# Final RMSNorm and output stage rewritten: on-chip transposes to token-major rows, per-token scaling, and a Sqrt-based inverse root; lambda scratch moved to a shared tag

A Trainium2 kernel in Tile, reviewed for correctness before it was run.

## The reference

~~~python
import math
import jax, jax.numpy as jnp
from jax import lax
import numpy as np
D_MODEL = 1024
BATCH = 1
SEQ = 256
DEPTH = 2
DEC_BATCH = 1
DEC_SEQ = 32
PAST_LEN = 512
CHUNK = 64
QBLK = 128
D_MIX = D_MODEL
A_WIDTH = D_MIX // 2
A_HEAD_DIM = 64
A_HEADS = A_WIDTH // (2 * A_HEAD_DIM)
A_VDIM = 2 * A_HEAD_DIM
ATTN_SCALE = A_HEAD_DIM ** -0.5
B_WIDTH = D_MIX // 4
POOL_WINDOWS = (2, 4, 8, 16)
N_POOL_GROUPS = len(POOL_WINDOWS)
POOL_GROUP = B_WIDTH // N_POOL_GROUPS
POOL_HIST = max(POOL_WINDOWS) - 1
C_WIDTH = D_MIX // 4
CONV_W = 3
D_FF = 2816
ROPE_THETA = 10000.0
EPS = 1e-6
NEG_INF = -1e30
D_IN = 3 * A_WIDTH + B_WIDTH + 3 * C_WIDTH
SPLITS = [A_WIDTH, 2 * A_WIDTH, 3 * A_WIDTH, 3 * A_WIDTH + B_WIDTH,
          3 * A_WIDTH + B_WIDTH + C_WIDTH, 3 * A_WIDTH + B_WIDTH + 2 * C_WIDTH]
kernel_name = 'hybrid_stream_diffattn_pool_conv_step'
F32 = jnp.float32
def rmsnorm(x, g):
    xf = x.astype(F32)
    y = xf * lax.rsqrt(jnp.mean(xf * xf, axis=-1, keepdims=True) + EPS)
    return (y * g.astype(F32)).astype(x.dtype)
def swiglu(x, wg, wu, wd):
    return (jax.nn.silu(x @ wg) * (x @ wu)) @ wd
def rope(x, pos):
    half = A_HEAD_DIM // 2
    inv = jnp.power(ROPE_THETA, -jnp.arange(half, dtype=F32) / half)
    ang = pos.astype(F32)[:, None] * inv[None, :]
    cos = jnp.cos(ang)[None, :, None, None, :]
    sin = jnp.sin(ang)[None, :, None, None, :]
    xf = x.astype(F32)
    x1, x2 = xf[..., :half], xf[..., half:]
    return jnp.concatenate([x1 * cos - x2 * sin, x2 * cos + x1 * sin], axis=-1).astype(x.dtype)
def diff_attend(q, k, v, mask, lam):
    s = jnp.einsum('bqhcd,bkhcd->bhcqk', q.astype(F32), k) * ATTN_SCALE
    if mask is not None:
        s = jnp.where(mask, s, NEG_INF)
    p = jax.nn.softmax(s, axis=-1)
    a = p[:, :, 0] - lam * p[:, :, 1]
    return jnp.einsum('bhqk,bkhe->bqhe', a, v)
def pool_mix(u_ext, pos, w_pool, scale):
    bsz, tot, _ = u_ext.shape
    t = tot - POOL_HIST
    uf = u_ext.astype(F32)
    cs = jnp.concatenate([jnp.zeros((bsz, 1, B_WIDTH), F32), jnp.cumsum(uf, axis=1)], axis=1)
    cur = uf[:, POOL_HIST:]
    outs = []
    for gi, w in enumerate(POOL_WINDOWS):
        lo, hi = gi * POOL_GROUP, (gi + 1) * POOL_GROUP
        wsum = cs[:, POOL_HIST + 1:, lo:hi] - cs[:, POOL_HIST + 1 - w:POOL_HIST + 1 - w + t, lo:hi]
        cnt = jnp.minimum(pos + 1, w).astype(F32)[None, :, None]
        outs.append(wsum / cnt - cur[..., lo:hi])
    d = jnp.stack(outs, axis=2)
    y = jnp.einsum('btgc,gce->btge', d, w_pool.astype(F32)).reshape(bsz, t, B_WIDTH)
    return (y * scale.astype(F32)).astype(u_ext.dtype)
def short_conv(v_ext, w):
    t = v_ext.shape[1] - (CONV_W - 1)
    y = w[0] * v_ext[:, 0:t]
    for j in range(1, CONV_W):
        y = y + w[j] * v_ext[:, j:j + t]
    return y
def run_trunk(x, pos, cache_k, cache_v, state_pool, state_conv, p):
    bsz, t, _ = x.shape
    new_k, new_v, new_pool, new_conv = [], [], [], []
    for l in range(DEPTH):
        h = rmsnorm(x, p['norm_ffn1'][l])
        x = x + 0.5 * swiglu(h, p['ffn1_gate'][l], p['ffn1_up'][l], p['ffn1_down'][l])
        h = rmsnorm(x, p['norm_mix'][l])
        z = h @ p['w_in'][l]
        q, k, v, u, hc, bg, cg = jnp.split(z, SPLITS, axis=-1)
        q = rope(q.reshape(bsz, t, A_HEADS, 2, A_HEAD_DIM), pos)
        k = rope(k.reshape(bsz, t, A_HEADS, 2, A_HEAD_DIM), pos)
        v = v.reshape(bsz, t, A_HEADS, A_VDIM)
        lam_init = 0.8 - 0.6 * math.exp(-0.3 * l)
        lq1, lk1 = p['lambda_q1'][l].astype(F32), p['lambda_k1'][l].astype(F32)
        lq2, lk2 = p['lambda_q2'][l].astype(F32), p['lambda_k2'][l].astype(F32)
        lam = jnp.exp(jnp.sum(lq1 * lk1)) - jnp.exp(jnp.sum(lq2 * lk2)) + lam_init
        cv = cg * hc
        if cache_k is None:
            kf, vf = k.astype(F32), v.astype(F32)
            nblk = t // QBLK
            qb = q.reshape(bsz, nblk, QBLK, A_HEADS, 2, A_HEAD_DIM).swapaxes(0, 1)
            key_chunk = jnp.arange(t) // CHUNK
            def blk(args):
                qi, bi = args
                q_chunk = (bi * QBLK + jnp.arange(QBLK)) // CHUNK
                mask = key_chunk[None, :] <= q_chunk[:, None]
                return diff_attend(qi, kf, vf, mask, lam)
            o = lax.map(blk, (qb, jnp.arange(nblk)))
            o = o.swapaxes(0, 1).reshape(bsz, t, A_HEADS, A_VDIM)
            pool_ext = jnp.concatenate([jnp.zeros((bsz, POOL_HIST, B_WIDTH), u.dtype), u], axis=1)
            conv_ext = jnp.concatenate([jnp.zeros((bsz, CONV_W - 1, C_WIDTH), cv.dtype), cv], axis=1)
        else:
            past = cache_k.shape[2]
            ck = cache_k[l].reshape(bsz, past, A_HEADS, 2, A_HEAD_DIM)
            k_all = jnp.concatenate([ck.astype(F32), k.astype(F32)], axis=1)
            v_all = jnp.concatenate([cache_v[l].astype(F32), v.astype(F32)], axis=1)
            o = diff_attend(q, k_all, v_all, None, lam)
            pool_ext = jnp.concatenate([state_pool[l].astype(u.dtype), u], axis=1)
            conv_ext = jnp.concatenate([state_conv[l].astype(cv.dtype), cv], axis=1)
        o = rmsnorm(o, p['subln'][l]) * (1.0 - lam_init)
        y_attn = o.reshape(bsz, t, A_WIDTH).astype(x.dtype)
        y_pool = pool_mix(pool_ext, pos, p['pool_w'][l], p['pool_scale'][l])
        y_conv = bg * short_conv(conv_ext, p['conv_w'][l])
        mix = jnp.concatenate([y_attn, y_pool, y_conv], axis=-1) @ p['w_out'][l]
        x = x + mix
        h = rmsnorm(x, p['norm_ffn2'][l])
        x = x + 0.5 * swiglu(h, p['ffn2_gate'][l], p['ffn2_up'][l], p['ffn2_down'][l])
        new_k.append(k.reshape(bsz, t, A_HEADS, 2 * A_HEAD_DIM))
        new_v.append(v)
        new_pool.append(pool_ext[:, -POOL_HIST:])
        new_conv.append(conv_ext[:, -(CONV_W - 1):])
    x = rmsnorm(x, p['final_norm'])
    return x, jnp.stack(new_k), jnp.stack(new_v), jnp.stack(new_pool), jnp.stack(new_conv)
def setup_inputs(seed: int = 0) -> dict:
    key = jax.random.key(seed)
    ks = jax.random.split(key, 32)
    def nrm(k, shape, s):
        return jax.random.normal(k, shape, F32) * s
    def gain(k, shape):
        return 1.0 + 0.1 * jax.random.normal(k, shape, F32)
    return {
        'x_prompt': nrm(ks[0], (BATCH, SEQ, D_MODEL), 1.0),
        'x_sample': nrm(ks[1], (DEC_BATCH, DEC_SEQ, D_MODEL), 1.0),
        'cache_k': nrm(ks[2], (DEPTH, DEC_BATCH, PAST_LEN, A_HEADS, 2 * A_HEAD_DIM), 1.0),
        'cache_v': nrm(ks[3], (DEPTH, DEC_BATCH, PAST_LEN, A_HEADS, A_VDIM), 1.0),
        'state_pool': nrm(ks[4], (DEPTH, DEC_BATCH, POOL_HIST, B_WIDTH), 1.0),
        'state_conv': nrm(ks[5], (DEPTH, DEC_BATCH, CONV_W - 1, C_WIDTH), 1.0),
        'norm_ffn1': gain(ks[6], (DEPTH, D_MODEL)),
        'ffn1_gate': nrm(ks[7], (DEPTH, D_MODEL, D_FF), D_MODEL ** -0.5),
        'ffn1_up': nrm(ks[8], (DEPTH, D_MODEL, D_FF), D_MODEL ** -0.5),
        'ffn1_down': nrm(ks[9], (DEPTH, D_FF, D_MODEL), D_FF ** -0.5),
        'norm_mix': gain(ks[10], (DEPTH, D_MODEL)),
        'w_in': nrm(ks[11], (DEPTH, D_MODEL, D_IN), D_MODEL ** -0.5),
        'lambda_q1': nrm(ks[12], (DEPTH, A_HEAD_DIM), 0.1),
        'lambda_k1': nrm(ks[13], (DEPTH, A_HEAD_DIM), 0.1),
        'lambda_q2': nrm(ks[14], (DEPTH, A_HEAD_DIM), 0.1),
        'lambda_k2': nrm(ks[15], (DEPTH, A_HEAD_DIM), 0.1),
        'subln': gain(ks[16], (DEPTH, A_VDIM)),
        'pool_w': nrm(ks[17], (DEPTH, N_POOL_GROUPS, POOL_GROUP, POOL_GROUP), POOL_GROUP ** -0.5),
        'pool_scale': gain(ks[18], (DEPTH, B_WIDTH)),
        'conv_w': nrm(ks[19], (DEPTH, CONV_W, C_WIDTH), CONV_W ** -0.5),
        'w_out': nrm(ks[20], (DEPTH, D_MIX, D_MODEL), D_MIX ** -0.5),
        'norm_ffn2': gain(ks[21], (DEPTH, D_MODEL)),
        'ffn2_gate': nrm(ks[22], (DEPTH, D_MODEL, D_FF), D_MODEL ** -0.5),
        'ffn2_up': nrm(ks[23], (DEPTH, D_MODEL, D_FF), D_MODEL ** -0.5),
        'ffn2_down': nrm(ks[24], (DEPTH, D_FF, D_MODEL), D_FF ** -0.5),
        'final_norm': gain(ks[25], (D_MODEL,)),
    }
def reference(x_prompt, x_sample, cache_k, cache_v, state_pool, state_conv,
              norm_ffn1, ffn1_gate, ffn1_up, ffn1_down, norm_mix, w_in,
              lambda_q1, lambda_k1, lambda_q2, lambda_k2, subln, pool_w, pool_scale, conv_w,
              w_out, norm_ffn2, ffn2_gate, ffn2_up, ffn2_down, final_norm):
    p = {
        'norm_ffn1': norm_ffn1, 'ffn1_gate': ffn1_gate, 'ffn1_up': ffn1_up, 'ffn1_down': ffn1_down,
        'norm_mix': norm_mix, 'w_in': w_in,
        'lambda_q1': lambda_q1, 'lambda_k1': lambda_k1, 'lambda_q2': lambda_q2, 'lambda_k2': lambda_k2,
        'subln': subln, 'pool_w': pool_w, 'pool_scale': pool_scale, 'conv_w': conv_w, 'w_out': w_out,
        'norm_ffn2': norm_ffn2, 'ffn2_gate': ffn2_gate, 'ffn2_up': ffn2_up, 'ffn2_down': ffn2_down,
        'final_norm': final_norm,
    }
    pos_prompt = jnp.arange(x_prompt.shape[1], dtype=jnp.int32)
    pos_sample = PAST_LEN + jnp.arange(x_sample.shape[1], dtype=jnp.int32)
    y_prompt, k_prompt, v_prompt, pool_prompt, conv_prompt = run_trunk(
        x_prompt, pos_prompt, None, None, None, None, p)
    y_sample, k_sample, v_sample, pool_sample, conv_sample = run_trunk(
        x_sample, pos_sample, cache_k, cache_v, state_pool, state_conv, p)
    return (y_prompt, y_sample, k_prompt, v_prompt, pool_prompt, conv_prompt,
            k_sample, v_sample, pool_sample, conv_sample)
_drawn_inputs = setup_inputs
def setup_inputs(seed=0):
    import zlib
    import numpy as np
    out = dict(_drawn_inputs(seed))
    spreads = {}
    factors = {}
    for name, (base, spread) in spreads.items():
        noise = np.random.default_rng([zlib.crc32(name.encode()), seed]).standard_normal(out[name].shape)
        drawn = base * np.exp(spread * noise) if base else spread * noise
        out[name] = __import__('jax').numpy.asarray(drawn.astype(out[name].dtype))
    for name, factor in factors.items():
        out[name] = (out[name] * factor).astype(out[name].dtype)
    return out
~~~

## The kernel before

This version passed the check below.

Parts that the change does not touch are left out, as marked.

~~~python
import math
from contextlib import ExitStack
import numpy as np
import concourse.bass as bass
import concourse.tile as tile
from concourse import mybir
from concourse.masks import make_identity
F32 = mybir.dt.float32
F32R = mybir.dt.float32r
I32 = mybir.dt.int32
AF = mybir.ActivationFunctionType
ALU = mybir.AluOpType
AX = mybir.AxisListType
ET = mybir.EngineType
PSUM = bass.MemoryType.PSUM
P = 128
D = 1024
KD = D // P
SEQ = 256
DEC = 32
T = SEQ + DEC
PAST = 512
DEPTH = 2
DFF = 2816
KF = DFF // P
H = 4
HD = 64
HIST = 15
EPS = 1e-6
NEG = -1e30
CH = 2048
WARM = 7
HEAD = 3
LATE = 5
UNIT = 2 * P
HK = T + HEAD * UNIT
RAW = KD + 2 * HK
SPLIT = 4
WINDOWS = (2, 4, 8, 16)
IN_ORDER = [0, 4, 1, 5, 8, 9, 2, 6, 10, 11, 3, 7, 14, 15, 12, 18, 13, 19, 16, 17]
NG = 7 * KD
C_SUB = NG
C_PSC = C_SUB + DEPTH
C_CW = C_PSC + 2 * DEPTH
C_SP = C_CW + 6 * DEPTH
C_SC = C_SP + 2 * DEPTH * HIST
NPAR = C_SC + 2 * DEPTH * 2
K_COS = 0
K_SIN = T
K_COR = 2 * T
K_INVW = K_COR + 32
K_UP = K_INVW + 2
NCON = K_UP + 1
R_LAM = 1 + NPAR + NCON
R_PW = R_LAM + DEPTH * 4 * HD
NREST = R_PW + DEPTH * 2 * P
def tile_step(ctx, tc, xT, head, w_gu, w_dn, w_in, w_out, rest, ck, cvp,
              yT, kT_o, vT_o, pool_o, conv_o):
    nc = tc.nc
    V, S, G, PE = nc.vector, nc.scalar, nc.gpsimd, nc.tensor
    const = ctx.enter_context(tc.tile_pool(name="const", bufs=1))
    xp = ctx.enter_context(tc.tile_pool(name="xp", bufs=1))
    raws = ctx.enter_context(tc.tile_pool(name="raws", bufs=3))
    wsp = ctx.enter_context(tc.tile_pool(name="wsp", bufs=5))
    tmp = ctx.enter_context(tc.tile_pool(name="tmp", bufs=2))
    ps_a = ctx.enter_context(tc.tile_pool(name="ps_a", bufs=4, space=PSUM))
    ps_s = ctx.enter_context(tc.tile_pool(name="ps_s", bufs=1, space=PSUM))
    ps_t = ctx.enter_context(tc.tile_pool(name="ps_t", bufs=2, space=PSUM))
# ... lines 69 to 78 left out
    def load_to(n):
        while pos[0] <= min(n, len(chunks) - 1):
            t = raws.tile([P, RAW], F32, tag="raw", name="raw")[:, 0:CH]
# ... lines 82 to 85 left out
    def split_to(n):
        while pos[1] <= min(n, len(chunks) - 1):
# ... lines 88 to 91 left out
            for a in range(2):
                wh = wsp.tile([P, 8, P], F32R, tag="wh", name="wh")
                wl = wsp.tile([P, 8, P], F32R, tag="wl", name="wl")
                src = r3[:, 8 * a:8 * a + 8, :]
                S.activation(wh, src, AF.Copy)
                V.tensor_tensor(wl, src, wh.bitcast(F32), ALU.subtract)
                pieces.append((wh, wl))
# ... lines 99 to 101 left out
    def next_chunk():
# ... lines 103 to 105 left out
        split_to(i + 1)
        return whl.pop(i)
    ones = const.tile([P, P], F32, tag="ones", name="ones")
    V.memset(ones, 1.0)
    xall = xp.tile([P, KD, T], F32, tag="x", name="xall")
    xs = [xall[:, k, :] for k in range(KD)]
    pos[0] = pos[1] = cur[0] = HEAD
    hx, hw = [], []
    def load_head(n):
        t = raws.tile([P, RAW], F32, tag="raw", name="raw")
        cuts = [KD, KD + HK, RAW]
        if n == 0:
            cuts = [0, KD + T + UNIT, KD + HK, KD + HK + T + UNIT, RAW]
        for lo, hi in zip(cuts, cuts[1:]):
            nc.sync.dma_start(t[:, lo:hi], head[n, :, lo:hi])
        if n == 0:
            G.tensor_copy(gains, t[:, 0:KD])
            g01.append(t[:, 0:2])
        for a in range(2):
            o = KD + a * HK
            hx.append(t[:, o:o + T])
            hw.append(t[:, o + T:o + HK].rearrange("p (a b) -> p a b", b=P))
    gains = const.tile([P, KD], F32, tag="gains", name="gains")
# ... lines 129 to 131 left out
    act0 = const.tile([P, 1], F32, tag="act0", name="act0")
    S.activation(act0, ones[:, 0:1], AF.Silu)
    rest_t = const.tile([P, NREST], F32, tag="rest", name="rest")
    par_t, con_t = rest_t[:, 1:1 + NPAR], rest_t[:, 1 + NPAR:1 + NPAR + NCON]
    lam_in = rest_t[:, R_LAM:R_LAM + DEPTH * 4 * HD].rearrange("p (a d) -> p a d", d=HD)
    pw_t = rest_t[:, R_PW:].rearrange("p (a d) -> p a d", d=P)
    def load_params(after):
        S.activation(rest_t[:, 0:1], after, AF.Copy)
        nc.sync.dma_start(rest_t, rest)
        S.activation(xall[:, 0, 0:1], after, AF.Copy)
        nc.sync.dma_start(xall, xT)
    def warm_up(n):
        warm = ps_a.tile([P, 512], F32, tag="acc", name="warm")
        for _ in range(n):
            PE.matmul(warm[:, 0:P], ones, ones, start=True, stop=True)
    warm_up(WARM)
    ident = const.tile([P, P], F32, tag="ident", name="ident")
    make_identity(nc, ident)
    mhalf = const.tile([P, 3], F32, tag="mhalf", name="mhalf")
    G.memset(mhalf, -0.5)
    xh = [None] * KD
    xl = [None] * KD
    ssum = [None, None]
    pss = []
    def operands(k, g):
        x, gc = (xs[k], par_t[:, g * KD + k:g * KD + k + 1]) if g else (hx[k], g01[0][:, k:k + 1] if k < 2 else gains[:, k:k + 1])
        xh[k] = xp.tile([P, T], F32R, tag=f"xh{k}", name=f"xh{k}")
        xl[k] = xp.tile([P, T], F32R, tag=f"xl{k}", name=f"xl{k}")
        if g == 0 and k < 2:
            V.tensor_scalar(xh[k], x, gc, None, ALU.mult)
        else:
            S.activation(xh[k], x, AF.Copy, scale=gc)
        V.scalar_tensor_tensor(xl[k], x, gc, xh[k].bitcast(F32), ALU.mult, ALU.subtract)
    def square(k, apart=0, x=None):
        sq = tmp.tile([P, T], F32, tag=("ssum" if k == 0 else "sq"), name="sq")
        S.activation(sq, xs[k] if x is None else x, AF.Square)
        if k == 0 or apart:
            ssum[apart] = sq
        else:
            V.tensor_tensor(ssum[0], ssum[0], sq, ALU.add)
    TB = ((0, 0, P), (P, 0, P), (T - P, SEQ - T + P, DEC))
    def stats_a():
        ps = ps_t.tile([P, 512], F32, tag="tp", name="ps_ss")
        for b, (t0, _, _) in enumerate(TB):
            PE.matmul(ps[:, b:b + 1], ssum[0][:, t0:t0 + P], ones[:, 0:1], start=True, stop=True)
        a = tmp.tile([P, 3], F32, tag="rs_a", name="rs_a")
        V.tensor_scalar(a, ps[:, 0:3], 1.0 / D, EPS, ALU.mult, ALU.add)
        return diag(a, False)
    def stats_last(part, pss):
        for b, (t0, _, _) in enumerate(TB):
            PE.matmul(pss[b][:, 0:1], ssum[part][:, t0:t0 + P], ones[:, 0:1], start=part == 0, stop=part == 1)
        if part == 0:
            return None
        a = tmp.tile([P, 3], F32, tag="rs_a", name="rs_a")
        for b in range(3):
            V.tensor_scalar(a[:, b:b + 1], pss[b][:, 0:1], 1.0 / D, EPS, ALU.mult, ALU.add)
        return diag(a, True)
    def diag(a, fast):
        r = tmp.tile([P, 3], F32, tag="rs_r", name="rs_r")
        G.tensor_tensor(r, a, mhalf, ALU.pow)
        dg = tmp.tile([P, T], F32, tag="rs_d", name="rs_d", bufs=1)
        for b, (_, o, n) in enumerate(TB):
            if fast and b == 1:
                S.activation(dg[:, b * P:b * P + n], ident[:, o:o + n], AF.Copy, scale=r[:, b:b + 1])
            else:
                V.tensor_scalar(dg[:, b * P:b * P + n], ident[:, o:o + n], r[:, b:b + 1], None, ALU.mult)
        return dg
    def stats_b(dg, sbuf=True):
        ps = ps_t.tile([P, 512], F32, tag="tp", name="ps_r")
        PE.matmul(ps[:, :T], ones, dg, start=True, stop=True)
        if not sbuf:
            return ps[:, :T], None
        R = tmp.tile([P, T], F32, tag="R", name="R")
        V.tensor_copy(R, ps[:, :T])
        return ps[:, :T], R
    def stats_wide():
        ps = ps_t.tile([P, 512], F32, tag="tp", name="ps_w")
        PE.matmul(ps[:, :T], ones, ssum[0], start=True, stop=True)
        a = tmp.tile([P, T], F32, tag="rs_d", name="rs_w", bufs=1)
        V.tensor_scalar(a, ps[:, :T], 1.0 / D, EPS, ALU.mult, ALU.add)
        sh = tmp.tile([P, T], I32, tag="rs_u", name="rs_u", bufs=1)
        V.tensor_scalar(sh, a.bitcast(I32), 1, None, ALU.logical_shift_right)
        y = tmp.tile([P, T], I32, tag="rs_y", name="rs_y", bufs=1)
        V.tensor_scalar(y, sh, -1.0, float(0x5f3759df), ALU.mult, ALU.add)
        w, u = y.bitcast(F32), sh.bitcast(F32)
        for it in range(3):
# ... lines 218 to 220 left out
        R = tmp.tile([P, T], F32, tag="R", name="R")
        V.tensor_scalar(R, w, -0.125, None, ALU.mult)
        return R
    def mm3(acc, w, b, mh, ml, first, last):
        wh, wl = w[b // 8]
        b = b % 8
        PE.matmul(acc, wh[:, b, :], mh, start=first, stop=False)
        PE.matmul(acc, wl[:, b, :], mh, start=False, stop=False)
        PE.matmul(acc, wh[:, b, :], ml, start=False, stop=last)
    def acc_tile():
        return ps_a.tile([P, 512], F32, tag="acc", name="acc")
    nlam = const.tile([P, DEPTH], F32, tag="nlam", name="nlam")
    gsub = const.tile([P, DEPTH], F32, tag="gsub", name="gsub")
    lam_s = const.tile([P, DEPTH * 2], F32, tag="lam_s", name="lam_s")
    def lambda_sums():
        lp = const.tile([P, DEPTH * 2, HD], F32, tag="lam_p", name="lam_p")
        la = lam_in.rearrange("o (a b) d -> o a b d", b=2)
        V.tensor_tensor(lp, la[:, :, 0, :], la[:, :, 1, :], ALU.mult)
        V.tensor_reduce(lam_s, lp, AX.X, ALU.add)
        for l in range(DEPTH):
            li = 0.8 - 0.6 * math.exp(-0.3 * l)
            V.tensor_scalar(gsub[:, l:l + 1], par_t[:, C_SUB + l:C_SUB + l + 1], 1.0 - li, None, ALU.mult)
    def lambdas():
        le = const.tile([P, DEPTH, 2], F32, tag="lam_e", name="lam_e")
        nc.scalar.activation(le.rearrange("p a b -> p (a b)"), lam_s, AF.Exp)
        V.tensor_tensor(nlam, le[:, :, 1], le[:, :, 0], ALU.subtract)
        for l in range(DEPTH):
            li = 0.8 - 0.6 * math.exp(-0.3 * l)
            V.tensor_scalar(nlam[:, l:l + 1], nlam[:, l:l + 1], -li, None, ALU.add)
    def first_tiles(hp):
        a6 = [acc_tile()[:, :T] for _ in range(4)]
        sc = ps_s.tile([P, 2, 512], F32, tag="sc", name="sc")
        a6 += [sc[:, 0, :T], sc[:, 1, :T]]
        pieces = []
        def split(k, a, b):
            if a == 0:
                pieces.append(tuple(wsp.tile([P, 8, P], F32R, tag=t, name=t) for t in ("wh", "wl")))
            wh, wl = pieces[k]
            sl = slice(a, b)
            S.activation(wh[:, sl, :], hw[k][:, sl, :], AF.Copy)
            V.tensor_tensor(wl[:, sl, :], hw[k][:, sl, :], wh[:, sl, :].bitcast(F32), ALU.subtract)
        def part(k, j, t):
            wh, wl = pieces[k]
            w, x = ((wh, xh), (wh, xl), (wl, xh))[t]
            for q in range(2):
                PE.matmul(a6[2 * j + q], w[:, 2 * j + q, :], x[k], start=k == 0 and t == 0,
                          stop=k == KD - 1 and t == 2)
        with tc.manual_schedule(engines={ET.Activation, ET.DVE, ET.SP}):
            for k in range(KD):
                if k == 3:
                    load_head(3)
                if k < 2:
                    operands(k, 0)
                    split(k, 0, 2)
                    split(k, 2, 6)
                else:
                    split(k, 0, 6)
                    operands(k, 0)
                if k > 0:
                    square(k - 1, 0, hx[k - 1])
                if k < 2:
                    for js in ((0,), (1, 2)):
                        for t in range(2):
                            for j in js:
                                part(k, j, t)
                    for j in range(HEAD):
                        part(k, j, 2)
                elif k < LATE:
                    for j in range(HEAD):
                        for t in range(3):
                            part(k, j, t)
            square(KD - 1, 0, hx[KD - 1])
            load_to(HEAD + 2)
            split_to(HEAD)
            early = []
            for j in range(HEAD):
                for k in range(LATE, KD):
                    for t in range(3):
                        part(k, j, t)
                out = [hp.tile([P, T], F32, tag=f"e{2 * j + q}", name="early") for q in range(2)]
                for q in range(2):
                    S.activation(out[q], a6[2 * j + q], AF.Copy)
                early.append((j, out))
        return early
    def ffn(g_next, first, last):
        with tc.tile_pool(name="hp", bufs=1) as hp:
            R = None
            hh = [hp.tile([P, T], F32R, tag=f"hh{j}", name=f"hh{j}") for j in range(KF)]
            hl = [hp.tile([P, T], F32R, tag=f"hl{j}", name=f"hl{j}") for j in range(KF)]
            def evac(j, a2):
                ag, au = a2
                t1 = tmp.tile([P, T], F32, tag="t1", name="t1")
                V.tensor_tensor(t1, ag[:, :T], R, ALU.mult)
                t2 = tmp.tile([P, T], F32, tag="t2", name="t2")
                V.tensor_tensor(t2, au[:, :T], R, ALU.mult)
                S.activation(t1, t1, AF.Silu)
                h = t2
                V.tensor_tensor(h, t1, t2, ALU.mult)
                S.activation(hh[j], h, AF.Copy)
                V.tensor_tensor(hl[j], h, hh[j].bitcast(F32), ALU.subtract)
            early = []
            if first:
                early = first_tiles(hp)
            for j in range(HEAD if first else 0, KF):
                w = next_chunk()
                if first and j == 8:
                    load_params(hh[j - 3][:, 0:1].bitcast(F32))
                if first and j == 16:
                    lambda_sums()
                if j == 2:
                    sc = ps_s.tile([P, 2, 512], F32, tag="sc", name="sc")
                    a2 = [sc[:, 0, :], sc[:, 1, :]]
                else:
                    a2 = [acc_tile() for _ in range(2)]
                for k in range(KD):
                    for q in range(2):
                        mm3(a2[q][:, :T], w, 2 * k + q, xh[k], xl[k], k == 0, k == KD - 1)
                    if not first and (j, k) == (0, 4):
                        R = stats_wide()
                    if first and (j, k) == (HEAD, 0):
                        dg = stats_a()
                    if first and (j, k) == (HEAD, 3):
                        R = stats_b(dg)[1]
                        for e in early:
                            evac(*e)
                        early = []
                if j < 2:
                    early.append((j, a2))
                    continue
# ... lines 350 to 352 left out
                evac(j, a2)
            w = None
            for m in range(KD):
                acc = acc_tile()
                for k in range(KF):
                    b = m * KF + k
                    if b % 16 == 0:
                        w = next_chunk()
                    mm3(acc[:, :T], w, b % 16, hh[k], hl[k], k == 0, k == KF - 1)
                    if last and b == KD * KF - 8:
                        sc = ps_s.tile([P, 2, 512], F32, tag="sc", name="sc")
                        pss.extend([sc[:, 0, :], sc[:, 1, :], ps_t.tile([P, 512], F32, tag="tp", name="ps_l")])
                        stats_last(0, pss)
                V.scalar_tensor_tensor(xs[m], acc[:, :T], 0.5, xs[m], ALU.mult, ALU.add)
                if not last:
                    operands(m, g_next)
                square(m, int(last and m == KD - 1))
                if last:
                    S.activation(yg[:, m, :], xs[m], AF.Copy, scale=par_t[:, 6 * KD + m:6 * KD + m + 1])
    def mixer(l, g_next):
        with tc.tile_pool(name="mp", bufs=1) as mp, tc.tile_pool(name="mt", bufs=2) as mt, \
                tc.manual_schedule(engines={ET.Activation, ET.DVE, ET.Pool}):
            kts = mp.tile([P, H, PAST + DEC], F32, tag="kts", name="kts")
            cvt = mp.tile([P, 4, H * P], F32, tag="cvt", name="cvt")
            vtk = mp.tile([P, 2, H * P], F32, tag="vtk", name="vtk")
            vsm = mp.tile([DEC, H * P], F32, tag="vsm", name="vsm")
            vcat = mp.tile([P, H, DEC], F32, tag="vcat", name="vcat")
            qT = [mp.tile([P, T], F32, tag=f"q{h}", name=f"q{h}") for h in range(H)]
            kT = [mp.tile([P, SEQ], F32, tag=f"k{h}", name=f"k{h}") for h in range(H)]
            mh = mp.tile([P, KD, T], F32R, tag="mh", name="mh")
            ml = mp.tile([P, KD, T], F32R, tag="ml", name="ml")
            cosR = mp.tile([P, T], F32, tag="cosR", name="cosR")
            sinR = mp.tile([P, T], F32, tag="sinR", name="sinR")
            es_t = mp.tile([P, 2, PAST + DEC], F32, tag="es", name="es_t")
            sms = mp.tile([P, 4], F32, tag="sms", name="sms")
            hcR = {}
            yc = {}
            R = [None]
            done = {}
            tasks = []
            clock = [0.0]
            free = {"sc": [0.0], "tp": [0.0, 0.0]}
            never = 1e9
            busy = {"act": 0.0, "dve": 0.0, "pool": 0.0}
            stage = [0.0, 0.0]
            LAG = 0.2
            MARGIN = 1.1
# ... lines 400 to 403 left out
            def start(g):
                t = [clock[0] + LAG, None, g]
                tasks.append(t)
                advance(t, t[0])
                return t
            def advance(t, at):
                stage[0] = stage[1] = at
                need = next(t[2], None)
                if need is None:
                    tasks.remove(t)
                else:
                    t[0], t[1] = stage[1] + LAG + need[0], need
            def ready_at(t):
                _, res, _, dep = t[1]
                at = t[0]
                if dep is not None:
                    at = max(at, done.get(dep, never) + LAG)
                return max(at + MARGIN, min(free[res])) if res else at
            def issue(t, at):
                _, res, cost, _ = t[1]
# ... lines 424 to 434 left out
            def poll():
                while True:
                    todo = min(((ready_at(t), n) for n, t in enumerate(tasks)), default=(never, 0))
                    if todo[0] > clock[0]:
                        return
# ... lines 440 to 454 left out
            def finish_until(keys):
# ... lines 456 to 459 left out
                clock[0] = max([clock[0]] + [done[k] for k in keys])
            def wait(res=None, cost=0.0, dep=None):
                return (0.0, res, cost, dep)
            class Costed:
# ... lines 464 to 482 left out
            V, S, G = Costed(nc.vector, "dve"), Costed(nc.scalar, "act"), Costed(nc.gpsimd, "pool")
# ... lines 484 to 488 left out
            def split_task(i):
# ... lines 490 to 492 left out
                for a in range(2):
                    wh = wsp.tile([P, 8, P], F32R, tag="wh", name="wh")
                    wl = wsp.tile([P, 8, P], F32R, tag="wl", name="wl")
# ... lines 496 to 511 left out
            def stats():
                ps = ps_t.tile([P, 512], F32, tag="tp", name="ps_ss")
                for b, (t0, _, _) in enumerate(TB):
                    PE.matmul(ps[:, b:b + 1], ssum[0][:, t0:t0 + P], ones[:, 0:1], start=True, stop=True)
                a = tmp.tile([P, 3], F32, tag="rs_a", name="rs_a")
                V.tensor_scalar(a, ps[:, 0:3], 1.0 / D, EPS, ALU.mult, ALU.add)
                r = tmp.tile([P, 3], F32, tag="rs_r", name="rs_r")
                G.tensor_tensor(r, a, mhalf, ALU.pow)
                yield wait()
                dg = tmp.tile([P, T], F32, tag="rs_d", name="rs_d", bufs=1)
# ... lines 522 to 524 left out
                ps = ps_t.tile([P, 512], F32, tag="tp", name="ps_r")
# ... lines 526 to 529 left out
                R[0] = tmp.tile([P, T], F32, tag="R", name="R")
                S.activation(R[0], ps[:, :T], AF.Copy)
            def rope(acc, h, isk):
                zw = mt.tile([P, T], F32, tag="zw", name="zw")
# ... lines 534 to 537 left out
                z = mt.tile([P, T], F32, tag="z", name="z")
# ... lines 539 to 550 left out
            def val(acc, h):
                v = mt.tile([P, SEQ], F32, tag="vT", name="vT")
# ... lines 553 to 557 left out
                tp = ps_t.tile([P, 512], F32, tag="tp", name="tpv")
# ... lines 559 to 565 left out
            def val_s():
                yield wait("tp", 0.22)
                tp = ps_t.tile([P, 512], F32, tag="tp", name="tpvs")
# ... lines 569 to 574 left out
            def attn_p(h):
                yield wait(dep=("q", h))
                yield wait("sc", 1.3, ("k", h))
                sc = ps_s.tile([P, 2, 512], F32, tag="sc", name="sc")
                for c in range(2):
# ... lines 580 to 585 left out
                nm = mt.tile([P, 4], F32, tag="nm", name="nm")
# ... lines 587 to 590 left out
                e = mt.tile([P, 2, 384], F32, tag="e", name="e")
                sm = mt.tile([P, 4], F32, tag="sm", name="sm")
# ... lines 593 to 599 left out
                fr = mt.tile([P, 2], F32, tag="fr", name="fr")
# ... lines 601 to 608 left out
                tp = ps_t.tile([P, 512], F32, tag="tp", name="tpa")
# ... lines 610 to 612 left out
                aT = mt.tile([P, 384], F32, tag="aT", name="aT")
# ... lines 614 to 617 left out
                o = ps_t.tile([P, 512], F32, tag="tp", name="o")
# ... lines 619 to 623 left out
            def finish(o, s1, n, dst, key):
                yield wait()
                on = mt.tile([P, 2, P], F32, tag="on", name="on")
                ssq = mt.tile([P, 2], F32, tag="ssq", name="ssq")
                for b in range(n):
                    S.activation(on[:, b, :], o[:, b * P:(b + 1) * P], AF.Square, accum_out=ssq[:, b:b + 1])
                t = mt.tile([P, 2], F32, tag="nf", name="nf")
# ... lines 631 to 634 left out
                f = mt.tile([P, 2], F32, tag="nf2", name="nf2")
# ... lines 636 to 641 left out
                tp = ps_t.tile([P, 512], F32, tag="tp", name="tpo")
# ... lines 643 to 654 left out
            def attn_s():
                yield wait(dep=("q", 3))
                yield wait(dep=("k", 3))
                for c in range(2):
                    yield wait("sc", 1.0)
                    sc = ps_s.tile([P, 2, 512], F32, tag="sc", name="scs")
                    r = slice(64 * c, 64 * c + 64)
# ... lines 662 to 666 left out
                    nm = mt.tile([P, 1], F32, tag="nms", name="nms")
# ... lines 668 to 674 left out
                fr = mt.tile([P, 1], F32, tag="frs", name="frs")
# ... lines 676 to 679 left out
                aT = mp.tile([P, 5, P], F32, tag="aTs", name="aTs")
                yield wait("tp", 0.87)
                tp = ps_t.tile([P, 512], F32, tag="tp", name="tps")
# ... lines 683 to 685 left out
                tp2 = ps_t.tile([P, 512], F32, tag="tp", name="tps2")
# ... lines 687 to 693 left out
                o = ps_t.tile([P, 512], F32, tag="tp", name="os")
# ... lines 695 to 701 left out
            def pool(acc, g):
                L = HIST + SEQ + HIST + DEC
                e = mt.tile([P, L], F32, tag="ext", name="ext")
# ... lines 705 to 712 left out
                w = mt.tile([P, L], F32, tag="ws", name="ws")
                w2 = mt.tile([P, L], F32, tag="ws2", name="ws2")
# ... lines 715 to 727 left out
                d = mt.tile([P, T], F32, tag="pd", name="pd")
# ... lines 729 to 734 left out
                yp = ps_t.tile([P, 512], F32, tag="tp", name="yp")
# ... lines 736 to 744 left out
            def times_R(acc, tag):
                t = mt.tile([P, T], F32, tag=tag, name=tag, bufs=1)
                V.tensor_tensor(t, acc[:, :T], R[0], ALU.mult)
                return t
            def conv(acc, g):
                L = 2 + SEQ + 2 + DEC
                e = mt.tile([P, L], F32, tag="ext", name="cext")
# ... lines 752 to 760 left out
                y = mt.tile([P, L], F32, tag="ws", name="cy")
# ... lines 762 to 768 left out
            def gate(acc, g):
# ... lines 770 to 772 left out
                m = mt.tile([P, T], F32, tag="pd", name="cm")
# ... lines 774 to 780 left out
            def after(mi, acc):
# ... lines 782 to 795 left out
                elif mi < 18:
                    start(gate(acc, mi - 16))
                else:
                    start(conv(acc, mi - 18))
            def residual(m, acc):
                V.tensor_tensor(xs[m], acc[:, :T], xs[m], ALU.add)
                yield wait()
                gc = par_t[:, g_next * KD + m:g_next * KD + m + 1]
                xh[m] = xp.tile([P, T], F32R, tag=f"xh{m}", name=f"xh{m}")
                xl[m] = xp.tile([P, T], F32R, tag=f"xl{m}", name=f"xl{m}")
                S.activation(xh[m], xs[m], AF.Copy, scale=gc)
                sq = tmp.tile([P, T], F32, tag=("ssum" if m == 0 else "sq"), name="sq")
                S.activation(sq, xs[m], AF.Square)
                yield wait()
                V.scalar_tensor_tensor(xl[m], xs[m], gc, xh[m].bitcast(F32), ALU.mult, ALU.subtract)
                if m == 0:
                    ssum[0] = sq
                else:
                    V.tensor_tensor(ssum[0], ssum[0], sq, ALU.add)
            nc.scalar.activation(act0, xl[0][:, 0:1].bitcast(F32), AF.Exp, scale=0.0)
            busy["act"] = 1.3
            w = chunk()
            a2 = [acc_tile() for _ in range(2)]
            for q in range(2):
                for k in range(KD - 1):
                    main(a2[q][:, :T], w, q * KD + k, xh[k], xl[k], k == 0, False)
                    if q == 1 and k == 2:
                        st = start(stats())
            for q in range(2):
                k = KD - 1
                main(a2[q][:, :T], w, q * KD + k, xh[k], xl[k], False, True)
            finish_task(st)
            for q in range(2):
# ... lines 829 to 831 left out
            for i in range(2, 20, 2):
                w = chunk()
                if i == 4:
                    nc.sync.dma_start(kts[:, :, 0:PAST], ck[l])
                if i == 8:
                    nc.sync.dma_start(cvt, cvp[l])
                for q in range(2):
                    acc = acc_tile()
                    for k in range(KD):
                        main(acc[:, :T], w, q * KD + k, xh[k], xl[k], k == 0, k == KD - 1)
                    after(IN_ORDER[i + q], acc)
            order = [4, 5, 0, 1, 2, 3, 6, 7]
            acc4 = [acc_tile() for _ in range(4)]
            for n in range(4):
                ks = order[2 * n:2 * n + 2]
                if n % 2 == 0:
                    w = chunk()
                finish_until([("m", k) for k in ks] + (["ms"] if 0 in ks else []))
                for q in range(4):
                    for a, k in enumerate(ks):
                        main(acc4[q][:, :T], w, (n % 2) * 8 + 2 * q + a, mh[:, k, :], ml[:, k, :],
                             k == order[0], k == order[-1])
                    if n == 3:
                        start(residual(q, acc4[q]))
            S.activation(act0, mh[:, 7, 0:1].bitcast(F32), AF.Silu, scale=0.0)
            for m in range(4, KD):
                if m % 2 == 0:
                    w = chunk()
                acc = acc_tile()
                for k in range(KD):
                    main(acc[:, :T], w, (m % 2) * KD + k, mh[:, k, :], ml[:, k, :], k == 0, k == KD - 1)
                start(residual(m, acc))
            finish_tasks()
    yg = None
    for l in range(DEPTH):
        ffn(3 * l + 1, l == 0, False)
        mixer(l, 3 * l + 2)
        if l + 1 == DEPTH:
            yp = ctx.enter_context(tc.tile_pool(name="yp", bufs=1))
            yg = yp.tile([P, KD, T], F32, tag="yg", name="yg")
        ffn(3 * l + 3, False, l + 1 == DEPTH)
    warm_up(4)
    dg = stats_last(1, pss)
    warm_up(6)
    R = stats_b(dg, False)[0]
    for n, (a, b) in enumerate(((0, 1), (1, 2), (2, 4), (4, 6), (6, 8))):
        for k in range(a, b):
            V.tensor_tensor(yg[:, k, :], yg[:, k, :], R, ALU.mult)
        (nc.scalar if n % 2 else nc.sync).dma_start(yT[:, a:b, :], yg[:, a:b, :])
_OUTS = [
    ((P, KD, T), F32),
    ((DEPTH, H, P, T), F32),
    ((DEPTH, H, P, T), F32),
    ((DEPTH, 2, 2, P, HIST), F32),
    ((DEPTH, 2, 2, P, 2), F32),
]
def _consts():
    half = HD // 2
    inv = np.power(np.float32(10000.0), -np.arange(half, dtype=np.float32) / np.float32(half)).astype(np.float32)
    pos = np.concatenate([np.arange(SEQ), PAST + np.arange(DEC)]).astype(np.float32)
    ang = (pos[None, :] * inv[:, None]).astype(np.float32).astype(np.float64)
    cos, sin = np.cos(ang).astype(np.float32), np.sin(ang).astype(np.float32)
    con = np.zeros((P, NCON), np.float32)
    for a in range(4):
        con[32 * a:32 * a + 32, K_COS:K_COS + T] = cos
        con[32 * a:32 * a + 32, K_SIN:K_SIN + T] = sin if a % 2 else -sin
    for g in range(2):
        for b in range(2):
            w = WINDOWS[2 * g + b]
            rows = slice(64 * b, 64 * b + 64)
            cnt = np.minimum(np.arange(16) + 1, w)
            con[rows, K_COR + 16 * g:K_COR + 16 * g + 16] = (w / cnt).astype(np.float32)
            con[rows, K_INVW + g] = 1.0 / w
    con[64:, K_UP] = 1.0
    return con
def _pack(i):
    i = {k: np.asarray(v) for k, v in i.items()}
    f = np.float32
    xT = np.concatenate([i['x_prompt'][0], i['x_sample'][0]], axis=0)
    xT = xT.reshape(T, KD, P).transpose(2, 1, 0)
    def gu(g, u):
        w = np.stack([g, u], axis=1).reshape(DEPTH, 2, KD, P, KF, P)
        return w.transpose(0, 4, 3, 2, 1, 5).reshape(DEPTH, KF, P, CH)
    def dn(w):
        w = w.reshape(DEPTH, KF, P, KD, P).transpose(0, 2, 3, 1, 4)
        return w.reshape(DEPTH, P, KF // 2, CH).transpose(0, 2, 1, 3)
    w_gu = np.stack([gu(i['ffn1_gate'], i['ffn1_up']), gu(i['ffn2_gate'], i['ffn2_up'])], axis=1)
    h = w_gu[0, 0, :HEAD].reshape(HEAD, P, KD, UNIT).transpose(1, 2, 0, 3).reshape(P, KD, HEAD * UNIT)
    h = np.concatenate([xT, h], axis=2).reshape(P, KD // 2, 2 * HK).transpose(1, 0, 2)
    head = np.zeros((KD // 2, P, RAW), f)
    head[:, :, KD:] = h
    head[0, :, :KD] = i['norm_ffn1'][0].reshape(KD, P).T
    w_dn = np.stack([dn(i['ffn1_down']), dn(i['ffn2_down'])], axis=1)
    w = i['w_in'].reshape(DEPTH, KD, P, 20, P).transpose(0, 3, 2, 1, 4)[:, IN_ORDER]
    w_in = w.reshape(DEPTH, 10, 2, P, KD, P).transpose(0, 1, 3, 2, 4, 5).reshape(DEPTH, 10, P, CH)
    w = i['w_out'].reshape(DEPTH, KD, P, KD, P).transpose(0, 3, 2, 1, 4)
    w1 = w[:, :4][:, :, :, [4, 5, 0, 1, 2, 3, 6, 7]].reshape(DEPTH, 4, P, 2, 2, 2, P)
    w1 = w1.transpose(0, 3, 2, 4, 1, 5, 6).reshape(DEPTH, 2, P, CH)
    w2 = w[:, 4:].reshape(DEPTH, 2, 2, P, KD, P).transpose(0, 1, 3, 2, 4, 5).reshape(DEPTH, 2, P, CH)
    w_out = np.concatenate([w1, w2], axis=1)
    cols = []
    for l in range(DEPTH):
        for n in ('norm_ffn1', 'norm_mix', 'norm_ffn2'):
            cols.append(i[n][l].reshape(KD, P).T)
    cols.append(i['final_norm'].reshape(KD, P).T)
    cols.append(i['subln'].T)
    cols.append(i['pool_scale'].reshape(DEPTH * 2, P).T)
    cols.append(i['conv_w'].reshape(DEPTH * 6, P).T)
    cols.append(i['state_pool'][:, 0].reshape(DEPTH, HIST, 2, P).transpose(3, 0, 2, 1).reshape(P, -1))
    cols.append(i['state_conv'][:, 0].reshape(DEPTH, 2, 2, P).transpose(3, 0, 2, 1).reshape(P, -1))
    par = np.concatenate(cols, axis=1)
    lamv = np.stack([np.stack([i['lambda_q1'], i['lambda_k1']], 1),
                     np.stack([i['lambda_q2'], i['lambda_k2']], 1)], 1).reshape(1, DEPTH * 4, HD)
    lamv = np.broadcast_to(lamv, (P, DEPTH * 4, HD))
    ck = i['cache_k'][:, 0].transpose(0, 3, 2, 1)
    cv = i['cache_v'][:, 0].reshape(DEPTH, 4, P, H * P).transpose(0, 2, 1, 3)
    pw = np.zeros((P, DEPTH * 2, P), f)
    for l in range(DEPTH):
        for g in range(4):
            r = slice(64 * (g % 2), 64 * (g % 2) + 64)
            pw[r, 2 * l + g // 2, r] = i['pool_w'][l, g]
    rest = np.concatenate([np.zeros((P, 1), f), par, _consts(), lamv.reshape(P, -1), pw.reshape(P, -1)], axis=1)
    return {'xT': xT, 'head': head, 'w_gu': w_gu, 'w_dn': w_dn, 'w_in': w_in, 'w_out': w_out,
            'rest': rest, 'ck': ck, 'cv': cv}
def kernel(**inputs):
    import concourse.bacc as _bacc
    from concourse.bass_utils import run_bass_kernel_spmd as _run
    nc = _bacc.Bacc("TRN2", target_bir_lowering=False, num_devices=1)
    arrays, args = {}, []
    for name, a in _pack(inputs).items():
        a = np.ascontiguousarray(a)
        arrays[f"in_{name}"] = a
        args.append(nc.dram_tensor(f"in_{name}", a.shape, mybir.dt.from_np(a.dtype), kind="ExternalInput").ap())
    for n, (shape, dt) in enumerate(_OUTS):
        args.append(nc.dram_tensor(f"out_{n}", shape, dt, kind="ExternalOutput").ap())
    with tile.TileContext(nc) as tc, ExitStack() as ctx, tc.manual_schedule(engines={mybir.EngineType.PE}):
        tile_step(ctx, tc, *args)
    r = _run(nc, [arrays], core_ids=[0])
    y, k, v, pool, conv = (np.asarray(r.results[0][f"out_{n}"]) for n in range(len(_OUTS)))
    y = y.transpose(2, 1, 0).reshape(T, D)
    k = k.transpose(0, 3, 1, 2)
    v = v.transpose(0, 3, 1, 2)
    pool = pool.transpose(2, 0, 4, 1, 3).reshape(2, DEPTH, 1, HIST, 2 * P)
    conv = conv.transpose(2, 0, 4, 1, 3).reshape(2, DEPTH, 1, 2, 2 * P)
    c = np.ascontiguousarray
    return (c(y[None, :SEQ]), c(y[None, SEQ:]), c(k[:, None, :SEQ]), c(v[:, None, :SEQ]), c(pool[0]), c(conv[0]),
            c(k[:, None, SEQ:]), c(v[:, None, SEQ:]), c(pool[1]), c(conv[1]))
~~~

## The change

The closing norm no longer broadcasts the inverse RMS over a feature-major tile before storing it. The gained activations are transposed by TensorE into PSUM as token rows, so the inverse RMS becomes a per-partition scalar that the PSUM evacuation applies, split between ScalarE and VectorE. The sum of squares for the first seven feature blocks is taken during the last down projection, and only the eighth remains at the end. The inverse root is a ScalarE Sqrt with one Newton correction on VectorE, its table is loaded early, and the output reaches DRAM as `(T, D)` with no host transpose.

~~~diff
--- before.py
+++ after.py
@@ -150,10 +150,9 @@
     mhalf = const.tile([P, 3], F32, tag="mhalf", name="mhalf")
     G.memset(mhalf, -0.5)
     xh = [None] * KD
     xl = [None] * KD
-    ssum = [None, None]
-    pss = []
+    ssum = [None]
     def operands(k, g):
         x, gc = (xs[k], par_t[:, g * KD + k:g * KD + k + 1]) if g else (hx[k], g01[0][:, k:k + 1] if k < 2 else gains[:, k:k + 1])
         xh[k] = xp.tile([P, T], F32R, tag=f"xh{k}", name=f"xh{k}")
         xl[k] = xp.tile([P, T], F32R, tag=f"xl{k}", name=f"xl{k}")
@@ -161,13 +160,13 @@
             V.tensor_scalar(xh[k], x, gc, None, ALU.mult)
         else:
             S.activation(xh[k], x, AF.Copy, scale=gc)
         V.scalar_tensor_tensor(xl[k], x, gc, xh[k].bitcast(F32), ALU.mult, ALU.subtract)
-    def square(k, apart=0, x=None):
+    def square(k, x=None):
         sq = tmp.tile([P, T], F32, tag=("ssum" if k == 0 else "sq"), name="sq")
         S.activation(sq, xs[k] if x is None else x, AF.Square)
-        if k == 0 or apart:
-            ssum[apart] = sq
+        if k == 0:
+            ssum[0] = sq
         else:
             V.tensor_tensor(ssum[0], ssum[0], sq, ALU.add)
     TB = ((0, 0, P), (P, 0, P), (T - P, SEQ - T + P, DEC))
     def stats_a():
@@ -175,36 +174,22 @@
         for b, (t0, _, _) in enumerate(TB):
             PE.matmul(ps[:, b:b + 1], ssum[0][:, t0:t0 + P], ones[:, 0:1], start=True, stop=True)
         a = tmp.tile([P, 3], F32, tag="rs_a", name="rs_a")
         V.tensor_scalar(a, ps[:, 0:3], 1.0 / D, EPS, ALU.mult, ALU.add)
-        return diag(a, False)
-    def stats_last(part, pss):
-        for b, (t0, _, _) in enumerate(TB):
-            PE.matmul(pss[b][:, 0:1], ssum[part][:, t0:t0 + P], ones[:, 0:1], start=part == 0, stop=part == 1)
-        if part == 0:
-            return None
-        a = tmp.tile([P, 3], F32, tag="rs_a", name="rs_a")
-        for b in range(3):
-            V.tensor_scalar(a[:, b:b + 1], pss[b][:, 0:1], 1.0 / D, EPS, ALU.mult, ALU.add)
-        return diag(a, True)
-    def diag(a, fast):
+        return diag(a)
+    def diag(a):
         r = tmp.tile([P, 3], F32, tag="rs_r", name="rs_r")
         G.tensor_tensor(r, a, mhalf, ALU.pow)
         dg = tmp.tile([P, T], F32, tag="rs_d", name="rs_d", bufs=1)
         for b, (_, o, n) in enumerate(TB):
-            if fast and b == 1:
-                S.activation(dg[:, b * P:b * P + n], ident[:, o:o + n], AF.Copy, scale=r[:, b:b + 1])
-            else:
-                V.tensor_scalar(dg[:, b * P:b * P + n], ident[:, o:o + n], r[:, b:b + 1], None, ALU.mult)
+            V.tensor_scalar(dg[:, b * P:b * P + n], ident[:, o:o + n], r[:, b:b + 1], None, ALU.mult)
         return dg
-    def stats_b(dg, sbuf=True):
+    def stats_b(dg):
         ps = ps_t.tile([P, 512], F32, tag="tp", name="ps_r")
         PE.matmul(ps[:, :T], ones, dg, start=True, stop=True)
-        if not sbuf:
-            return ps[:, :T], None
         R = tmp.tile([P, T], F32, tag="R", name="R")
         V.tensor_copy(R, ps[:, :T])
-        return ps[:, :T], R
+        return R
     def stats_wide():
         ps = ps_t.tile([P, 512], F32, tag="tp", name="ps_w")
         PE.matmul(ps[:, :T], ones, ssum[0], start=True, stop=True)
         a = tmp.tile([P, T], F32, tag="rs_d", name="rs_w", bufs=1)
@@ -232,9 +217,9 @@
     nlam = const.tile([P, DEPTH], F32, tag="nlam", name="nlam")
     gsub = const.tile([P, DEPTH], F32, tag="gsub", name="gsub")
     lam_s = const.tile([P, DEPTH * 2], F32, tag="lam_s", name="lam_s")
     def lambda_sums():
-        lp = const.tile([P, DEPTH * 2, HD], F32, tag="lam_p", name="lam_p")
+        lp = tmp.tile([P, T], F32, tag="t1", name="lam_p")[:, 0:DEPTH * 2 * HD].rearrange("p (a d) -> p a d", d=HD)
         la = lam_in.rearrange("o (a b) d -> o a b d", b=2)
         V.tensor_tensor(lp, la[:, :, 0, :], la[:, :, 1, :], ALU.mult)
         V.tensor_reduce(lam_s, lp, AX.X, ALU.add)
         for l in range(DEPTH):
@@ -276,9 +261,9 @@
                 else:
                     split(k, 0, 6)
                     operands(k, 0)
                 if k > 0:
-                    square(k - 1, 0, hx[k - 1])
+                    square(k - 1, hx[k - 1])
                 if k < 2:
                     for js in ((0,), (1, 2)):
                         for t in range(2):
                             for j in js:
@@ -288,9 +273,9 @@
                 elif k < LATE:
                     for j in range(HEAD):
                         for t in range(3):
                             part(k, j, t)
-            square(KD - 1, 0, hx[KD - 1])
+            square(KD - 1, hx[KD - 1])
             load_to(HEAD + 2)
             split_to(HEAD)
             early = []
             for j in range(HEAD):
@@ -339,9 +324,9 @@
                         R = stats_wide()
                     if first and (j, k) == (HEAD, 0):
                         dg = stats_a()
                     if first and (j, k) == (HEAD, 3):
-                        R = stats_b(dg)[1]
+                        R = stats_b(dg)
                         for e in early:
                             evac(*e)
                         early = []
                 if j < 2:
@@ -359,17 +344,20 @@
                     if b % 16 == 0:
                         w = next_chunk()
                     mm3(acc[:, :T], w, b % 16, hh[k], hl[k], k == 0, k == KF - 1)
                     if last and b == KD * KF - 8:
-                        sc = ps_s.tile([P, 2, 512], F32, tag="sc", name="sc")
-                        pss.extend([sc[:, 0, :], sc[:, 1, :], ps_t.tile([P, 512], F32, tag="tp", name="ps_l")])
-                        stats_last(0, pss)
+                        close.sums_before()
+                if last and m == KD - 1:
+                    close.finish(acc)
+                    break
                 V.scalar_tensor_tensor(xs[m], acc[:, :T], 0.5, xs[m], ALU.mult, ALU.add)
                 if not last:
                     operands(m, g_next)
-                square(m, int(last and m == KD - 1))
+                square(m)
                 if last:
-                    S.activation(yg[:, m, :], xs[m], AF.Copy, scale=par_t[:, 6 * KD + m:6 * KD + m + 1])
+                    S.activation(close.yg[:, m, :], xs[m], AF.Copy, scale=par_t[:, 6 * KD + m:6 * KD + m + 1])
+                if last and m == 0:
+                    S.activation(act0, xs[0][:, 0:1], AF.Sqrt, scale=0.0)
     def mixer(l, g_next):
         with tc.tile_pool(name="mp", bufs=1) as mp, tc.tile_pool(name="mt", bufs=2) as mt, \
                 tc.manual_schedule(engines={ET.Activation, ET.DVE, ET.Pool}):
             kts = mp.tile([P, H, PAST + DEC], F32, tag="kts", name="kts")
@@ -861,26 +849,72 @@
                 for k in range(KD):
                     main(acc[:, :T], w, (m % 2) * KD + k, mh[:, k, :], ml[:, k, :], k == 0, k == KD - 1)
                 start(residual(m, acc))
             finish_tasks()
-    yg = None
+    class Close:
+        def __init__(self):
+            self.yg = yp.tile([P, KD, T], F32, tag="yg", name="yg")
+            self.yt = [yp.tile([P, D], F32, tag=f"yt{b}", name=f"yt{b}") for b in range(3)]
+        def sums(self, c, sq):
+            for b, (t0, _, _) in enumerate(TB):
+                PE.matmul(self.ps[:, c + b:c + b + 1], sq[:, t0:t0 + P], ones[:, 0:1], start=True, stop=True)
+        def sums_before(self):
+            self.ps = ps_t.tile([P, 512], F32, tag="tp", name="ps_l")
+            self.a = yp.tile([P, 3], F32, tag="rl_a", name="rl_a")
+            self.sums(0, ssum[0])
+            V.tensor_scalar(self.a, self.ps[:, 0:3], 0.25 / D, 0.25 * EPS, ALU.mult, ALU.add)
+        def finish(self, acc):
+            with tc.manual_schedule(engines={ET.Activation, ET.DVE, ET.SP}):
+                self.finish_all(acc)
+        def finish_all(self, acc):
+            m = KD - 1
+            sq = tmp.tile([P, T], F32, tag="sq", name="sq")
+            for lo, hi in ((0, P), (P, 2 * P), (2 * P, T)):
+                V.scalar_tensor_tensor(xs[m][:, lo:hi], acc[:, lo:hi], 0.5, xs[m][:, lo:hi], ALU.mult, ALU.add)
+                S.activation(sq[:, lo:hi], xs[m][:, lo:hi], AF.Square)
+            V.tensor_scalar(self.yg[:, m, :], xs[m], par_t[:, 6 * KD + m:6 * KD + m + 1], None, ALU.mult)
+            sc = ps_s.tile([P, 2, 512], F32, tag="sc", name="sc")
+            half = [[acc_tile(), acc_tile()], [acc_tile(), ps_t.tile([P, 512], F32, tag="tp", name="yt_p")],
+                    [sc[:, 0, :], sc[:, 1, :]]]
+            def turn(b, ms):
+                t0 = TB[b][0]
+                for m in ms:
+                    o = m % 4 * P
+                    PE.transpose(half[b][m // 4][:, o:o + P], self.yg[:, m, t0:t0 + P], ident)
+            turn(0, range(7))
+            self.sums(3, sq)
+            turn(0, [7])
+            turn(1, range(8))
+            turn(2, range(8))
+            s, r, t = (yp.tile([P, 3], F32, tag=f"rl_{n}", name=f"rl_{n}") for n in "srt")
+            V.scalar_tensor_tensor(self.a, self.ps[:, 3:6], 0.25 / D, self.a, ALU.mult, ALU.add)
+            S.activation(s, self.a, AF.Sqrt)
+            V.reciprocal(t, s)
+            V.tensor_tensor(t, t, self.a, ALU.mult)
+            V.tensor_tensor(t, t, s, ALU.add)
+            V.reciprocal(r, t)
+            def out(b, lo, hi):
+                t0, p0, n = TB[b]
+                p = slice(p0, p0 + n)
+                dst = self.yt[b].rearrange("p (a c) -> p a c", a=2)[p, :, lo:hi]
+                S.activation(dst[:, 0, :], half[b][0][p, lo:hi], AF.Copy, scale=r[p, b:b + 1])
+                V.tensor_scalar(dst[:, 1, :], half[b][1][p, lo:hi], r[p, b:b + 1], None, ALU.mult)
+                t = slice(t0 + p0, t0 + p0 + n)
+                nc.sync.dma_start(yT[t, :].rearrange("t (a c) -> t a c", a=2)[:, :, lo:hi], dst)
+            out(0, 0, 256)
+            out(0, 256, 512)
+            out(1, 0, 512)
+            out(2, 0, 512)
+    close = None
     for l in range(DEPTH):
         ffn(3 * l + 1, l == 0, False)
         mixer(l, 3 * l + 2)
         if l + 1 == DEPTH:
             yp = ctx.enter_context(tc.tile_pool(name="yp", bufs=1))
-            yg = yp.tile([P, KD, T], F32, tag="yg", name="yg")
+            close = Close()
         ffn(3 * l + 3, False, l + 1 == DEPTH)
-    warm_up(4)
-    dg = stats_last(1, pss)
-    warm_up(6)
-    R = stats_b(dg, False)[0]
-    for n, (a, b) in enumerate(((0, 1), (1, 2), (2, 4), (4, 6), (6, 8))):
-        for k in range(a, b):
-            V.tensor_tensor(yg[:, k, :], yg[:, k, :], R, ALU.mult)
-        (nc.scalar if n % 2 else nc.sync).dma_start(yT[:, a:b, :], yg[:, a:b, :])
 _OUTS = [
-    ((P, KD, T), F32),
+    ((T, D), F32),
     ((DEPTH, H, P, T), F32),
     ((DEPTH, H, P, T), F32),
     ((DEPTH, 2, 2, P, HIST), F32),
     ((DEPTH, 2, 2, P, 2), F32),
@@ -967,9 +1001,8 @@
     with tile.TileContext(nc) as tc, ExitStack() as ctx, tc.manual_schedule(engines={mybir.EngineType.PE}):
         tile_step(ctx, tc, *args)
     r = _run(nc, [arrays], core_ids=[0])
     y, k, v, pool, conv = (np.asarray(r.results[0][f"out_{n}"]) for n in range(len(_OUTS)))
-    y = y.transpose(2, 1, 0).reshape(T, D)
     k = k.transpose(0, 3, 1, 2)
     v = v.transpose(0, 3, 1, 2)
     pool = pool.transpose(2, 0, 4, 1, 3).reshape(2, DEPTH, 1, HIST, 2 * P)
     conv = conv.transpose(2, 0, 4, 1, 3).reshape(2, DEPTH, 1, 2, 2 * P)
~~~

## The check

The check is the build for the chip, then a run in the instruction-level simulator with its race detector on. The run must end, and the outputs must be finite and agree with the reference within bounds. The ways it can end:

A. it passes
B. a data race: two accesses to the same memory (SBUF, PSUM or DRAM) that nothing orders, a PSUM bank conflict among them
C. a semaphore race: a wait that different increments can meet, or an increment or clear that is not ordered with a wait and can change what the wait sees
D. deadlock or hang: instructions wait on each other for ever, whether the build finds the cycle, the simulator stops, or the run times out
E. NaN or inf turns up in an output or on the way
F. wrong values: finite, but they differ from the reference by more than the check allows
G. a read of memory that was never written or still holds another tile's data, or an access out of bounds
H. the build refuses the kernel: no space, an operand or instruction that the hardware rules do not allow, or a check of the builder such as low-precision accumulation
I. the chip stops the program with an error

## The review, before the run

**PSUM slots (most pressure).** The pools hold 4 + 2 + 2 = 8 banks, and the tail uses all of them.
- `acc`: the live `acc` of m=7 plus three calls in `half` make four of four. The three new tiles take the slots of m=4, 5 and 6, whose VectorE residuals are earlier in the code.
- `tp`: `ps_l` and `yt_p` fill both slots, and no third `tp` tile is asked for.
- `sc`: `bufs=1`, last used at j=2 of the same ffn and long evacuated.

Within each tag, first writes follow `tile()` order (A and B in `turn(0)`, then C and `yt_p`, then `sc`), so slot order creates no cycle.

**Engine order inside `finish`.**
- PE: rest of m=7, `turn(0, range(7))`, `sums(3, sq)`, `turn(0, [7])`, `turn(1)`, `turn(2)`.
- VectorE: three residual slices, `yg[:, 7]`, the update of `self.a`, the Newton steps, evacuation.
- ScalarE: three Squares, Sqrt, evacuation.

`sums(3)` needs the Squares, which need the residuals, which need only the m=7 matmuls. Sqrt needs `self.a`, which needs `sums(3)`. Every edge points to something earlier in each queue, so there is no cycle.

**Bank sharing.** `sums(3, sq)` writes columns 3:6 of the bank whose columns 0:3 VectorE reads in `sums_before`. Tile orders same-bank accesses, and columns 0:3 are not read again. Each column is a one-matmul group, so a `start=True` that clears the bank's bits loses nothing. In the evacuation ScalarE always reads `half[b][0]` and VectorE `half[b][1]`. These are different banks for every b, including `sc[:, 0, :]` and `sc[:, 1, :]`. The Trainium skill (PSUM page) makes two engines on one bank and quadrant at once an error, and with this split the two engines do not share a bank here.

**Sum timing.** `b == KD * KF - 8` is 168, so m=7 and k=14. `square(6)` is already in the code, so `ssum[0]` covers blocks 0 to 6. `finish_all` supplies block 7 alone, and the `break` prevents a second residual or square.

**Layout.** A transpose puts tokens on partitions and features at `m % 4 * P` within half `m // 4`, giving feature m·128+p, which matches `xT`. Block 2 reads tokens 160..287 and keeps partitions 96..127. `t = slice(t0 + p0, t0 + p0 + n)` then gives rows 256..287. All operands there start at partition 96. The four `out` calls cover columns 0..1023 of 288 rows exactly once. `_OUTS[0]` is `(T, D)` and the host transpose is gone, so the two sides agree.

**Numerics.** `self.a` ends as v/4, where v is the mean square plus EPS. With s ≈ √v/2, the code forms a/s + s ≈ √v and takes its reciprocal, so r = 1/√v. The Newton step squares the relative error of Sqrt. The preload `AF.Sqrt, scale=0.0` yields 0.

**Uninitialised or stale reads.** `sq` is written in three slices covering 0..287 before `sums(3)`. Only rows 96..127 of `yt[2]` are written, and only those are stored. The two stores of `yt[0]` use disjoint column ranges, so the second evacuation does not touch bytes in flight.

**SBUF.** The last ffn holds about 117.5 KB of base pools, 50.7 KB of `hp` and 21.6 KB of `yp`, roughly 190 KB. The mixer, which built before, needs more: `mp` alone is about 60 KB and the visible `mt` tags about 28 KB.

**`lam_p` in tag `t1`.** It uses 256 of 288 columns. Its slot lies between the `t1` tiles of j=15 and j=16. It waits for the `rest` DMA, which depends on `hh[5]`. Nothing earlier waits on it.

**Python scope.** `yp` and `close` are closure cells set before the last `ffn` call. `t` in `out` is local. All visible callers of `square`, `diag` and `stats_b` match the new signatures.

**Least trusted place:** the end of `finish_all`, where the tail uses all eight banks and its engines follow a fixed order.

Chances: A 90%, B 3%, C 1%, D 2%, E 0.5%, F 1%, G 0.5%, H 1.5%, I 0.5%.

Forecast: A

## The result

The version passed the check. It also gave the right result on a Trainium2 chip.

## Why

**Eight banks, all in use.** The pools give 4 `acc`, 2 `tp` and 2 for `sc`. In the tail, `acc` serves the tile of m=7 and three new ones, `tp` holds `ps_l` and `yt_p`, and `sc` gives the last two. The three new `acc` tiles take the slots of m=4, 5 and 6. Their readers are the residuals `V.scalar_tensor_tensor(xs[m], acc[:, :T], 0.5, ...)`, earlier in the code and dependent only on earlier instructions.

No tile in the tail therefore waits for another tile of the tail. Had more tiles been asked for, so that a transpose needed the slot of `half[0]`, then the place of `self.sums(3, sq)` would matter. `half[0]` is freed by `out`, which needs `r`, which needs `sums(3)`. With `sums(3)` behind that transpose in PE's fixed order, PE would wait for a slot that only its own later instruction could free (not run).

**Three fixed queues.** `sums(3)` waits for the Squares, those for the residual slices, those for the m=7 matmuls. The Sqrt waits for `self.a`, which waits for `sums(3)`. On VectorE, `yg[:, m, :]` for m=7 is written before the update of `self.a`, and PE first needs it at `turn(0, [7])`. None of these waits leads back to the instruction that waits.

**Sums in one bank.** Part one writes columns 0:3, part two columns 3:6, each with `start=True, stop=True`, and VectorE adds them through `self.a`. The skill's PSUM page says that a `start` clears the written-bits of the whole bank in the quadrants it touches. If both parts had shared columns, with the second part accumulating, part one's later starts would already have cleared the earlier columns' bits, and the second part would overwrite there (not run). The earlier version, which did accumulate, used three banks.

**Which blocks are counted.** `KD * KF - 8` is 168, which is m=7, k=14, since m=7 begins at 154. By then `square(6)` has been issued, so `ssum[0]` holds blocks 0 to 6. `finish_all` squares block 7 into its own `sq`, and `break` skips the ordinary `square(m)`. A trigger below 154 would have lost block 6 (not run).

**Token rows.** Block 2 transposes tokens 160..287, and only partitions 96..127 are scaled and stored, as rows 256..287. Sums, PSUM rows, `r` and `yt` share that offset because all use `TB`. Features land at `m % 4 * P` in half `m // 4`, which is m·128+p. `_OUTS[0]` and the dropped host transpose changed together; leaving the host transpose in would have raised an error, since it names three axes of a two-dimensional array (not run).

**Root.** With a = v/4 and s near √v/2, `t` becomes a/s + s, near √v, so r is near 1/√v. The factor 0.25 must stand on both sums and on `EPS`, and it does. The step squares the relative error of the Sqrt.

**Scratch.** `lam_p` uses 256 of the 288 columns of a `t1` tile. Its input waits for the `rest` load, which depends on `hh[5]`, so nothing that this input waits for lies behind it.

The single passing run does not show which of these had slack. The lines left out are not vouched for here, beyond the fact that the whole built and ran correctly.

## On a chip

The skill's page on ScalarE activation LUTs gives the chip's Sqrt table a generation budget of 65536 ULP and a measured maximum of 58 ULP on [1,2). The Newton lines in the code reduce that error, and the chip run reported above gave the right result, which settles it for the inputs that were run.

## The review in hindsight

The forecast of A was right. The deciding steps were the bank count ("The pools hold 4 + 2 + 2 = 8 banks, and the tail uses all of them") and the walk through the three queues ending in "Every edge points to something earlier in each queue". Together they closed deadlock and slot reuse, the main hazards of a tail that fills PSUM.

The arithmetic on `b == KD * KF - 8`, with the note on `break`, closed the double or missing sum, and the row check for block 2 closed the layout.

The SBUF paragraph compares the last ffn with the mixer. Its conclusion holds because `yp` is opened only after the last `mixer` call, so the two peaks never add. The review does not say so, which is an omission in the argument, not an error. It also passes over the written-bits for the packed transposes; they are safe because each column range is written once and nothing accumulates there.

## What to carry to other kernels

When a change fills every PSUM bank, list the live tiles per tag, find whose slot each new tile takes, and check that nothing which that slot's last reader waits for stands, in its engine's order, behind an instruction that waits for the new tile. When partial sums share a bank and a quadrant, check that each has its own columns and that no group is still accumulating there when another group's `start` is issued, because a `start` on trn2 clears the bank's written-bits in its quadrants. When an output layout changes, check the declared shape, the store's rows and the host code together.
